# A change to a kernel

A Trainium2 kernel in raw Bass. Each change is traced through the code before it is run; then its result is given, and at the end why.

## The inputs

From the reference program:

~~~python
D_MODEL = 2048
BATCH = 1
SEQ = 256
DEPTH = 2
DEC_BATCH = 8
DEC_SEQ = 8
PAST_LEN = 2048
PAGE_SIZE = 128
N_META = 16
N_EVEN = (DEPTH + 1) // 2
N_ODD = DEPTH // 2
D_A = D_MODEL // 2
H_A = 8
BS_A = D_A // H_A
CONV_A = 4
C_RG = 8.0
D_B = D_MODEL // 2
H_B = 8
DK_B = D_B // H_B
DV_B = D_B // H_B
CHUNK_B = 64
LB_FLOOR = 1e-30
D_C = D_MODEL // 2
GROUP_C = 16
G_C = D_C // GROUP_C
P_C = 64
D_FF = ((8 * D_MODEL // 3 + 127) // 128) * 128
CONV_F = 3
EPS = 1e-6
EVEN_SPLITS = (D_A, D_A, D_B, D_B, D_B, D_B)
EVEN_SPLIT_IDX = tuple(int(v) for v in np.cumsum(EVEN_SPLITS)[:-1])
kernel_name = "hybrid_rglru_hgrn2_s5_convffn_step"
F32 = jnp.float32
~~~

The reference program's inputs, by name, type and shape:

~~~text
x_prompt: float32 [1, 256, 2048]
x_sample: float32 [8, 8, 2048]
state_a_conv: float32 [1, 8, 3, 1024]
state_a_h: float32 [1, 8, 1024]
state_b_S: float32 [1, 8, 8, 128, 128]
state_c_re: float32 [1, 8, 64, 64]
state_c_im: float32 [1, 8, 64, 64]
state_ffn_conv: float32 [2, 8, 2, 5504]
meta_tokens: float32 [16, 2048]
g_mix: float32 [2, 2048]
w_in_e: float32 [1, 2048, 6144]
conv_a_w: float32 [1, 4, 1024]
conv_a_b: float32 [1, 1024]
w_ra: float32 [1, 8, 128, 128]
b_ra: float32 [1, 8, 128]
w_ia: float32 [1, 8, 128, 128]
b_ia: float32 [1, 8, 128]
lam_a: float32 [1, 1024]
lb_logits: float32 [1, 1024]
gn_b: float32 [1, 1024]
w_out_e: float32 [1, 2048, 2048]
w_in_c: float32 [1, 2048, 1024]
lam_re: float32 [1, 64, 64]
lam_im: float32 [1, 64, 64]
log_dt: float32 [1, 64]
bmat_re: float32 [1, 64, 64, 16]
bmat_im: float32 [1, 64, 64, 16]
cmat_re: float32 [1, 64, 16, 64]
cmat_im: float32 [1, 64, 16, 64]
d_skip: float32 [1, 1024]
w_glu_v: float32 [1, 1024, 2048]
w_glu_g: float32 [1, 1024, 2048]
g_ffn: float32 [2, 2048]
w_up: float32 [2, 2048, 5504]
w_gate: float32 [2, 2048, 5504]
conv_f_w: float32 [2, 3, 5504]
conv_f_b: float32 [2, 5504]
w_down: float32 [2, 5504, 2048]
g_final: float32 [2048]
~~~

## The kernel

This version passes the check below. Parts that the changes do not touch are left out, as marked.

~~~python
import numpy as np
import concourse.bass as bass
from concourse import mybir
from contextlib import ExitStack
F32 = mybir.dt.float32
F32R = mybir.dt.float32r
U32 = mybir.dt.uint32
ALU = mybir.AluOpType
ACT = mybir.ActivationFunctionType
ds = bass.ds
P = 128
D = 2048
DC = D // P
META, SEQ = 16, 256
TP = META + SEQ
NS, LS = 8, 8
T = TP + NS * LS
DA = D // 2
HEADS = DA // P
# ... lines 20 to 23 left out
RING = 4
TILE_K = 8
TW = TILE_K * P
PARTS = [(0, 15), (15, 14), (29, 14)]
G5, C5, P5 = 64, 16, 64
# ... lines 29 to 35 stand in the diff
PCH = TP // CH
LEVELS = (0, 1, 2, 4, 8, 16, 32, 64, 128, 256)
NLV = len(LEVELS)
LVR, LVT = 16, NLV + 1
LV_HALF = {5: 1, 6: 2, 7: 4, 8: 5, 9: 7, 10: 8}
LV_END = {4: 0, 6: 3, 8: 6, 10: 9}
DECAYS = {2: (0, 168), 4: (168, 84), 8: (252, 42), 16: (294, 17), 32: (311, 8), 64: (319, 4), 128: (323, 2)}
POOL_HEAD, DVE_HEAD = 9, 12
# ... lines 44 to 53 stand in the diff
                  ("conv_f_w", 258), ("conv_f_b", 86),
                  ("conv_a_w", 32), ("conv_a_b", 8), ("b_ra", 8), ("b_ia", 8), ("lam_a", 8), ("lb", 8),
                  ("gn_b", 8), ("d_skip", 8), ("a_h", 64), ("a_conv", 192)):
# ... lines 57 to 59 left out
class Steps:
    def __init__(self, eng, sem):
        self.eng, self.sem, self.base, self.k, self.i, self.per = eng, sem, 0, 0, None, 0
    def then(self, ins):
        ins.then_inc(self.sem, 1)
        self.k += 1
        if self.i is None:
            self.eng.wait_ge(self.sem, self.base + self.k)
        else:
            self.eng.wait_ge(self.sem, self.i * self.per + (self.base + self.k))
# ... lines 70 to 73 left out
    def need(self, k):
        if self.i is None:
            self.eng.wait_ge(self.sem, self.base + k)
        else:
            self.eng.wait_ge(self.sem, self.i * self.per + (self.base + k))
    def enter(self, i, per, first=0):
        self.base += self.k - first * per
        self.k, self.i, self.per = 0, i, per
    def leave(self, end):
        assert self.k == self.per, (self.k, self.per)
        self.base += end * self.per
        self.k, self.i = 0, None
class Phase:
# ... lines 87 to 93 left out
    def group(self, i, r):
        return i * self.groups + (self.group0 + r)
    def bank(self, r):
# ... lines 97 to 120 left out
STORES_A = len(conv_row_parts(216, 24)) + 2
STORES_F = len(conv_row_parts(774, 86))
STORES_C = 4
def build(nc, a, o):
    PH, _ = plan()
    ctx = ExitStack()
    with ctx:
        def sb(name, shape, dt=F32):
            return ctx.enter_context(nc.sbuf_tensor(name, shape, dt))
        def sem(name):
            return ctx.enter_context(nc.semaphore(name))
# ... lines 132 to 136 left out
        ident = sb("ident", [P, P])
# ... lines 138 to 140 left out
        ssq = sb("ssq", [P, T])
        sq = sb("sq", [P, T])
        hlast = sb("hlast", [P, 1 + NS, HEADS])
        ncva = sb("ncva", [P, 1 + NS, 3, HEADS])
        tiny = sb("tiny", [P, 12, HEADS])
# ... lines 146 to 148 left out
        def place(name, shape, at, dt=F32):
# ... lines 150 to 153 left out
        act, at_h = place("act", [P, 16, 2, T], 0, F32R)
        h, at_u = place("h", [P, DC, 2, T], at_h, F32R)
        def union(at, *items):
            out = []
            for name, shape in items:
                t, at = place(name, shape, at)
                out.append(t)
            return out
# ... lines 162 to 168 left out
        slot_bytes = 2 * T * 4
        sqj, tsq, tss, DG = union(0, ("sqj", [P, 3, 4, D // 4]), ("tsq", [P, 3, 4]), ("tss", [P, 4]), ("DG", [P, 3, P]))
        XC, RT = union(14 * slot_bytes, ("XC", [P, T]), ("RT", [P, T]))
        UPW = 2 + TP + NS * (2 + LS)
        UP, CV, GT, AC, SF, NCF, srow, orow = union(
            at_u, ("UP", [P, UPW]), ("CV", [P, UPW]), ("GT", [P, T]), ("AC", [P, T]),
            ("SF", [P, NS * 2, FFC]), ("NCF", [P, 1 + NS, 2, FFC]), ("srow", [P, 6, P]), ("orow", [P, 7, P]))
# ... lines 176 to 194 stand in the diff
        CTs5 = (CT1, CT2, CT3, CT4)
        GS, VT = union(at_u, ("GS", [P, T]), ("VT", [P, T]))
        yg, yo = union(at_u, ("yg", [P, 2, T]), ("yo", [P, 3, D]))
        wide = [ctx.enter_context(nc.psum_tensor(f"banks{4 * i}", [P, 4, 512], F32)) for i in range(2)]
        bank = [wide[i // 4][:, i % 4, :] for i in range(8)]
        BA = (bank[3], bank[4])
        BM = (bank[5], bank[6])
# ... lines 202 to 209 left out
        evac = sem("evac")
# ... lines 211 to 213 left out
        ms_done = sem("ms_done")
# ... lines 215 to 223 left out
        out_dma = sem("out_dma")
# ... lines 225 to 233 left out
        wr_in, ss_in, s_out = sem("wr_in"), sem("ss_in"), sem("s_out")
        up_in, cv0, cv2, gelu, prod = sem("up_in"), sem("cv0"), sem("cv2"), sem("gelu"), sem("prod")
        sf_in, sf_t, sf_c = sem("sf_in"), sem("sf_t"), sem("sf_c")
# ... lines 237 to 246 stand in the diff
        flat = lambda x: x.rearrange("(c p) -> c p", p=P)
        rowsets = [
            [(a["g_mix"].rearrange("l (c p) -> (l c) p", p=P), 32), (a["g_ffn"].rearrange("l (c p) -> (l c) p", p=P), 32),
             (flat(a["g_final"]), 16)],
# ... lines 251 to 258 left out
        def x_columns(eng, g):
            xp, xsm = a["x_prompt"][0], a["x_sample"].rearrange("s t d -> (s t) d")
            cols = slice(g * (D // 4), (g + 1) * (D // 4))
            for t, r0, r1, src in ((0, 0, META, a["meta_tokens"]), (0, META, P, xp[0:P - META]), (1, 0, P, xp[P - META:2 * P - META]),
                                   (2, 0, META, xp[2 * P - META:SEQ]), (2, META, META + NS * LS, xsm)):
                eng.dma_start(xin[r0:r1, t, cols], src[:, cols]).then_inc(x_in[g], 16)
# ... lines 265 to 276 left out
        def decays(h):
            if h == 1:
                return FM[:, 0:T]
            at, n = DECAYS[h]
# ... lines 281 to 285 left out
        EM_AT = {1: 0, 2: 168, 4: 252, 8: 294, 16: 311, 32: 319, 64: 323}
# ... lines 287 to 289 left out
        def by_block(t):
            prompt = t[:, 0:TP].rearrange("p (c i e) -> p e i c", i=CH // STEP, e=STEP)
            return prompt[:, :, 1:4, :], prompt[:, :, 0, :], t[:, TP:T].rearrange("p (s b e) -> p e b s", b=LS // STEP, e=STEP)
# ... lines 293 to 323 stand in the diff
            for g in (0, 2, 3):
                x_columns(e, g)
            def load(ph, i, j, w, k0, kn, c):
                e.wait_ge(split, ph.tile(i, j) + 1)
                e.dma_start(raw[:, j % RING, 0:kn * P].rearrange("p (k n) -> p k n", k=kn),
                            w[k0 * P:(k0 + kn) * P, ds(c, P)].rearrange("(k p) n -> p k n", p=P)) \
# ... lines 330 to 332 left out
            for j in range(12):
                load(ph, 0, j, a["w_in_e"][0], 8 * (j % 2), 8, columns[j // 2])
                if j == RING - 1:
                    e.dma_start(masks[:], a["c_masks"]).then_inc(rows_in, 16)
                    for q, sets in enumerate(rowsets):
                        r = 0
                        for src, n in sets if q else ():
                            e.dma_start(rows[r:r + n, q, :], src).then_inc(rows_in, 16)
# ... lines 341 to 367 left out
        def _(e):
# ... lines 369 to 478 left out
            first = PH["wout"]
# ... lines 480 to 491 left out
            def store_rows(src, parts, dst_p, dst_s):
                for q, r0, n, whose, to in parts:
                    dst = dst_p if whose == "p" else dst_s
# ... lines 495 to 575 left out
            def poles(b, j):
# ... lines 577 to 586 left out
                if (b, j) == (4, 0):
                    e.wait_ge(t5, 2)
                    for r in range(2):
                        for hb in range(2):
                            for g in range(2):
                                rowsl = slice(g * P5, (g + 1) * P5)
                                src = bank[3 + 2 * r + hb][rowsl].rearrange("p (q g c) -> p q g c", g=2, c=C5)[:, :, g, :]
                                sc.activation(C0[rowsl, r, 16 * hb:16 * hb + 16, :], src, ACT.Copy)
                    e.wait_ge(t5, 3)
                    sc.activation(st5.rearrange("p s r k -> p (s r k)"), bank[2], ACT.Copy).then_inc(c0_made, 1)
# ... lines 597 to 601 left out
            for i in range(4):
                for j in range(4):
# ... lines 604 to 606 left out
                    if (i, j) in BX_COPIED:
                        k = BX_COPIED.index((i, j))
                        for b in range(4):
                            r, hb = b // 2, b % 2
                            e.wait_ge(bt_t, 4 * k + b + 1)
                            sc.activation(BT[:, 4 * hb:4 * hb + 4, k, r, :], bank[2 + b].rearrange("p (j n) -> p j n", j=4),
                                          ACT.Copy).then_inc(bt_c, 1)
            e.wait_ge(bx_used, STEP)
            for g in range(2):
# ... lines 616 to 632 stand in the diff
                    e.wait_ge(act_lo, 16 + FFC + k - YS_RING + 1)
                ys = ys5[:, k % YS_RING]
                for to, x in zip(by_block(ys), blocked(bank[(4 + k) % 8][:, 0:STEP * XW])):
                    order = "p e i c -> p c i e" if len(to.shape) == 4 else "p e c -> p c e"
                    ins = sc.activation(to.rearrange(order), x.rearrange(order), ACT.Gelu_apprx_tanh)
# ... lines 638 to 650 stand in the diff
                    round_tile(ph, i, j)
                    if j % 2:
                        e.wait_ge(used, ph.tile(i, j) + 1 + CREDIT)
                        sc.activation(GS[:], bank[j][:, 0:T], ACT.Sigmoid).then_inc(gsig, 1)
# ... lines 655 to 665 stand in the diff
            for c in range(DC):
                e.wait_ge(y_t, c + 1)
                sc.activation(yo[:, 0:2, c * P:(c + 1) * P], bank[c % 2][:, 0:256].rearrange("p (a n) -> p a n", a=2), ACT.Copy)
                sc.activation(yo[0:64, 2, c * P:(c + 1) * P], bank[c % 2][0:64, 256:384], ACT.Copy).then_inc(y_c, 1)
                if c % 4 == 3:
                    c0, c1 = (c - 3) * P, (c + 1) * P
                    e.wait_ge(y_c, c + 1)
                    e.dma_start(o["y_prompt"][0, 0:P, c0:c1], yo[:, 0, c0:c1]).then_inc(out_dma, 16)
                    e.dma_start(o["y_prompt"][0, P:2 * P, c0:c1], yo[:, 1, c0:c1]).then_inc(out_dma, 16)
                    e.dma_start(o["y_sample"].rearrange("s t d -> (s t) d")[:, c0:c1], yo[0:64, 2, c0:c1]).then_inc(out_dma, 16)
            e.wait_ge(out_dma, 16 * (STORES_A + 2 * STORES_F + STORES_C + 12))
            e.wait_ge(s_out, 32 * HEADS + 16)
        @block.gpsimd
        def _(e):
            gp = nc.gpsimd
            st = Steps(e, pchain)
            def square(xc):
                st.then(gp.tensor_tensor(sq[:], xc, xc, ALU.mult))
                gp.tensor_tensor(ssq[:], ssq[:], sq[:], ALU.add).then_inc(ssq_added, 1)
            e.wait_ge(once, 1)
            e.wait_ge(rows_t, 9)
            with e.Fori(0, HEADS) as i:
                n = i + 1
                e.dma_start(WR[:, 0, :], a["w_ra"][0, ds(i, 1)].rearrange("a k n -> k (a n)")).then_inc(wr_in, 16)
                e.dma_start(WR[:, 1, :], a["w_ia"][0, ds(i, 1)].rearrange("a k n -> k (a n)")).then_inc(wr_in, 16)
# ... lines 691 to 695 left out
                e.wait_ge(evac, PH["head"].group(i, 1) + 1 + BANK_CREDIT)
                e.wait_ge(inter, i + 1)
                gp.tensor_tensor(QF[:], Q[:], FM[:], ALU.mult).then_inc(lv_ready, 1)
                for s in range(1, NLV - 1):
                    h, cols = LEVELS[s], level_cols(LEVELS[s])
                    e.wait_ge(lv_done, i * NLV + (s + 1))
                    by = lambda k: decays(h)[:, k:cols // h:2].unsqueeze(2).to_broadcast([P, cols // (2 * h), h])
# ... lines 703 to 708 left out
                    if s == 5:
# ... lines 710 to 712 left out
                        ends = st.mark(gp.tensor_tensor(FE[:], f, ones[:, 0:NS], ALU.mult))
# ... lines 714 to 719 left out
                gp.tensor_tensor(TVM[0:80], TV[0:80, 2:3, :].to_broadcast([80, NS, P]),
                                 M8[0:80].unsqueeze(2).to_broadcast([80, NS, P]), ALU.mult).then_inc(tvm, 1)
# ... lines 722 to 724 left out
                gp.tensor_tensor(IG[:, 1:T], IG[:, 1:T], RT[:, 1:T], ALU.mult).then_inc(b_ready, 1)
                st.leave(HEADS)
            def squares(ph, groups, norm):
                e.wait_ge(ms_done, norm)
                st.then(gp.memset(ssq[:], 0.0))
                with e.Fori(0, ph.bodies) as i:
                    st.enter(i, 2)
                    for r in range(2):
                        e.wait_ge(evac, ph.group(i, groups[r]) + 1 + BANK_CREDIT)
# ... lines 734 to 736 left out
            def load_past(l):
                src = a["state_ffn_conv"][l].rearrange("s r (c p) -> (s r c) p", p=P)
                for q in range(6):
                    w = min(P, 688 - q * P)
                    e.dma_start(srow[0:w, q, :], src[q * P:q * P + w]).then_inc(sf_in, 16)
# ... lines 742 to 745 left out
            e.wait_ge(ms_done, 2)
# ... lines 747 to 749 left out
            for r, n in enumerate(("bmat_re", "bmat_im")):
                e.dma_start(Bn[:, r], a[n][0].rearrange("(q g) p c -> (g p) q c", g=2)).then_inc(in5, 16)
            for r, n in enumerate(("cmat_re", "cmat_im")):
                e.dma_start(CN[:, r], a[n][0].rearrange("(j g) c p -> (g c) j p", g=8)).then_inc(in5, 16)
# ... lines 754 to 777 stand in the diff
            gp.memset(U5[:], 0.0).then_inc(u5_zero, 1)
            st.then(gp.memset(BX[:], 0.0))
            for g in range(2):
                rowsl = slice(g * P5, (g + 1) * P5)
                ins = gp.tensor_copy(diagonal(BX, g), B2[rowsl].rearrange("p r (j q) c -> p (r j) q c", q=4))
            ins.then_inc(bx_made, 1)
# ... lines 784 to 814 stand in the diff
        @block.vector
        def _(e):
# ... lines 817 to 824 left out
            def lo_of_x(c, g, hn):
                e.wait_ge(h_hi, hn)
                hi = part(h, c, 0).bitcast(F32)
                v.scalar_tensor_tensor(out=part(h, c, 1), in0=one(X, c), scalar=prm[:, ds(c + g, 1)], in1=hi,
                                       op0=ALU.mult, op1=ALU.subtract).then_inc(h_lo, 1)
            def norm_inverse(n):
                e.wait_ge(ms_done, n + 1)
# ... lines 832 to 834 left out
            v.memset(tiny[:, 11, 0:1], 0.0).then_inc(split, CREDIT)
            v.memset(tiny[:, 11, 1:2], 0.0).then_inc(used, CREDIT)
            v.memset(tiny[:, 11, 2:3], 0.0).then_inc(evac, BANK_CREDIT)
            v.memset(tiny[:, 11, 3:4], 0.0).then_inc(inter, 1)
            v.memset(tiny[:, 11, 4:5], 0.0).then_inc(s_done, NS)
            v.memset(tiny[:, 11, 5:6], 0.0).then_inc(s_out, 16)
# ... lines 841 to 843 left out
            for w in EM_AT:
                n = P // (2 * w)
                at = EM_AT[w]
# ... lines 847 to 906 left out
            def head(i, ended):
                n = i + 1
                def level(s):
                    h, src = LEVELS[s], BA[s % 2]
# ... lines 911 to 1030 left out
            first = PH["wout"]
# ... lines 1032 to 1108 left out
            def ffn(l, gnext, norm_next):
                for p, (f0, n) in enumerate(PARTS):
# ... lines 1111 to 1161 left out
                    end = last and l == 1
# ... lines 1163 to 1179 left out
            for i in range(ph.bodies):
                for j in range(4):
                    split_tile(ph, i, j)
                    if i == 0 and j == 1:
                        norm_inverse(NORMS["win"])
                        e.wait_ge(out_dma, 16 * (STORES_A + STORES_F))
                    if j % 2:
                        multiplied(ph, i, j)
                        e.wait_ge(u5_zero, 1)
# ... lines 1189 to 1252 stand in the diff
            for u in range(4):
# ... lines 1254 to 1261 stand in the diff
            ph = PH["glu"]
            with e.Fori(0, ph.bodies) as i:
                st.enter(i, 2)
                for j in range(4):
                    split_tile(ph, i, j)
                    if j % 2:
# ... lines 1268 to 1270 left out
                        v.tensor_tensor(one(X, c), one(X, c), VT[:], ALU.add).then_inc(evac, 2)
# ... lines 1272 to 1281 left out
        def _(e):
            pe = nc.tensor
            def tile(ph, i, j, kn, x, b, first, last, halfway=None, t0=0, before_last=None):
                e.wait_ge(split, ph.tile(i, j) + 1 + CREDIT)
                slot, out = j % RING, bank[b][:, t0:T]
# ... lines 1287 to 1352 left out
            def head(i, ended):
                n = i + 1
                for j in range(12):
# ... lines 1356 to 1362 left out
                    half = None
                    if j in LV_HALF:
                        half = lambda: level(i, LV_HALF[j])
                    elif j == 0 and ended:
                        half = lambda: keys_turned(i - 1)
# ... lines 1368 to 1435 left out
            for t in range(8):
                half = None
                if t == 0:
                    half = lambda: keys_turned(HEADS - 1)
                if t == 1:
                    half = lambda: end_of(HEADS - 1, 5)
# ... lines 1442 to 1458 left out
            def last_turned(l, qs):
                flat = NCF.rearrange("p s r f -> p (s r f)")
# ... lines 1461 to 1556 left out
            def win(i, first=False):
                for j in range(4):
# ... lines 1559 to 1562 left out
                    tile(ph, i, j, 8, from_h(8 * (j % 2)), ph.bank(j // 2), j % 2 == 0, j % 2 == 1)
                    if first and j == 1:
                        mean_squares(NORMS["win"])
                    if (i, j) in BX_TURNED:
                        tables(BX_TURNED.index((i, j)))
# ... lines 1568 to 1595 stand in the diff
                    e.wait_ge(ends5, k // 2 + 1)
# ... lines 1597 to 1612 stand in the diff
                for j in range(4):
                    free(ph, i, j)
# ... lines 1615 to 1620 stand in the diff
            past_turned(1, range(4, 6))
            with e.Fori(5, 8) as i:
                glu(i)
# ... lines 1624 to 1655 left out
~~~

## The check

Each version is built for the chip and then run in the instruction-level simulator with its race detector on. The run must end, and the outputs must be finite and agree with the reference within bounds. A version can fail by a data race, a semaphore race, a deadlock, NaN or inf, wrong values, a read of memory that it has not written, or a refusal by the build. The simulator fills memory that was never written with NaN and refuses most reads of bytes that still belong to an earlier tile.

## Change 1, to the kernel above

~~~diff
--- before.py
+++ after.py
@@ -29,7 +29,7 @@
 PAIRS = G5 // 2
 CH = 16
 STEP = 4
-BLK = 2 + CH + NS
+BLK = 1 + CH + NS
 XW = STEP * BLK
 QUARTER = PAIRS // 4
 DEAD = META - 2
@@ -44,10 +44,10 @@
 CREDIT = 4
 BANK_CREDIT = 3
 WOUT_BANK = (0, 1, 2, 4)
-YS_RING = 3
+YS_RING, SPREAD_RING = 3, 3
 BX_TURNED = [(0, 3), (1, 3), (2, 2), (3, 1)]
 BX_COPIED = [(1, 0), (2, 0), (2, 3), (3, 2)]
-POWERS = (1, 2, 3, 4, 8, 12, 16)
+POWERS = (1, 2, 3, 4, 8, 12, 16, 32, 48)
 COL = {}
 _n = 0
 for _name, _w in (("g_mix", 32), ("g_ffn", 32), ("g_final", 16),
@@ -176,19 +176,24 @@
         BT, BX, st5 = union(0, ("BT", [P, 8, STEP, 2, P]), ("BX", [P, 2, 8, P]), ("st5", [P, NS, 2, PAIRS]))
         cq, = union(14 * slot_bytes, ("cq", [P, PAIRS, C5]))
         cp, = union(at_u + 11424, ("cp", [P, PAIRS, C5]))
-        m0, m1 = union(0, ("m0", [P, 2, 16 * (1 + CH + NS)]), ("m1", [P, 2, 16 * (1 + CH + NS)]))
-        SC, cm5, fin5, ys5, sp5 = union(
-            8 * slot_bytes, ("SC", [P, PCH, 2, PAIRS]), ("cm5", [P, 2, 2, PAIRS]), ("fin5", [P, 1 + NS, 2, PAIRS]),
-            ("ys5", [P, YS_RING, T]), ("sp5", [P, 2, 2, 3, CH, QUARTER]))
-        cpq, = union(4 * 16 * P * STEP, ("cpq", [P, 2, 2, PAIRS, C5]))
-        xs, CT3, CT4 = union(at_h, ("xs", [P, 2, PAIRS, XW]), ("CT3", [P, 8, 2, P]), ("CT4", [P, 8, 2, P]))
+        m0, m1 = union(0, ("m0", [P, 2, QUARTER * BLK]), ("m1", [P, 2, QUARTER * BLK]))
+        SCt, g0, g1 = union(8 * slot_bytes, ("SCt", [P, 2, PAIRS, PCH]), ("g0", [P, 2, 3, 4, PAIRS]), ("g1", [P, 2, 3, 4, PAIRS]))
+        ys5, = union(8 * slot_bytes + 4352, ("ys5", [P, YS_RING, T]))
+        CT3, = union(4 * 16 * P * STEP, ("CT3", [P, 8, 2, P]))
+        xs, CT4, SC, fin5 = union(at_h, ("xs", [P, 2, PAIRS, XW]), ("CT4", [P, 8, 2, P]), ("SC", [P, PCH, 2, PAIRS]),
+                                  ("fin5", [P, 1 + NS, 2, PAIRS]))
+        cpq, = union(at_h + 4 * (2 * PAIRS * XW + 16 * P), ("cpq", [P, 2, 2, PAIRS, C5]))
+        io5o, = union(4 * 16 * P * STEP, ("io5o", [2 * PAIRS, 9, P]))
         U5, K5 = union(at_u, ("U5", [P, 8, STEP * XW]), ("K5", [P, STEP, 8, 2 * C5]))
+        sp5, = union(at_u, ("sp5", [P, SPREAD_RING, 2, QUARTER, 4, CH]))
+        sq5, = union(at_u + 4 * 8 * STEP * XW, ("sq5", [P, 2, QUARTER, 3, CH]))
         bp, bq = union(at_u + 4 * 8 * STEP * XW, ("bp", [P, PAIRS, C5]), ("bq", [P, PAIRS, C5]))
-        io5o, = union(at_u + 4096, ("io5o", [2 * PAIRS, 9, P]))
+        A64 = ncva.rearrange("p s r c -> p (s r c)")[:, 0:3 * PAIRS].rearrange("p (k q) -> p k q", k=3)
         at_f = at_u + 18080
-        CT1, CT2, C0, B2, AP5, eye5, tw5 = union(
+        CT1, CT2, C0, B2, AP5, eye5 = union(
             at_f, ("CT1", [P, 8, 2, P]), ("CT2", [P, 8, 2, P]), ("C0", [P, 2, PAIRS, C5]), ("B2", [P, 2, PAIRS, C5]),
-            ("AP5", [P, 3, len(POWERS), PAIRS]), ("eye5", [P, 2 * C5]), ("tw5", [P, 2, PAIRS]))
+            ("AP5", [P, 3, len(POWERS), PAIRS]), ("eye5", [P, 2 * C5]))
+        tw5, = union(at_u + 11424, ("tw5", [P, 2, PAIRS]))
         r5, CN, io5, Bn = union(at_f, ("r5", [PAIRS, 16, P]), ("CN", [P, 2, 8, P5]), ("io5", [2 * PAIRS, NS, P]),
                                 ("Bn", [P, 2, PAIRS, C5]))
         CX, = union(at_f, ("CX", [P, 2, 8, P]))
@@ -237,10 +242,11 @@
         nc_t, nc_c, nc_v = sem("nc_t"), sem("nc_c"), sem("nc_v")
         in5, a5v, a5a, t5, x5, x5a, x5v, st_in = (sem(n) for n in ("in5", "a5v", "a5a", "t5", "x5", "x5a", "x5v", "st_in"))
         a_made, b2_made, cx_made, c0_made, ap_made, ct_made = (sem(n) for n in ("a_made", "b2_made", "cx_made", "c0_made", "ap_made", "ct_made"))
+        ct4_zero, ct4_made = sem("ct4_zero"), sem("ct4_made")
         u5_zero, bx_made, bx_used, bt_t, bt_c, k_spread, k_made = (
             sem(n) for n in ("u5_zero", "bx_made", "bx_used", "bt_t", "bt_c", "k_spread", "k_made"))
-        scan5, carried, ends5, spread5, fin_made, fs_t, fs_c, y_made, y5g = (
-            sem(n) for n in ("scan5", "carried", "ends5", "spread5", "fin_made", "fs_t", "fs_c", "y_made", "y5g"))
+        scan5, kconv, quarters, fourth, carried, ends5, spread5, fin_made, fs_t, fs_c, y_made, y5g = (
+            sem(n) for n in ("scan5", "kconv", "quarters", "fourth", "carried", "ends5", "spread5", "fin_made", "fs_t", "fs_c", "y_made", "y5g"))
         gsig = sem("gsig")
         yg_done, y_t, y_c = sem("yg_done"), sem("y_t"), sem("y_c")
         block = ctx.enter_context(nc.Block())
@@ -293,31 +299,31 @@
         def blocked(t):
             steps = t.rearrange("p (e x) -> p e x", e=STEP)
             late = steps[:, :, 0:3 * BLK].rearrange("p e (i x) -> p e i x", x=BLK)
-            return (late[:, :, :, 1:1 + PCH], steps[:, :, 3 * BLK:3 * BLK + PCH],
-                    steps[:, :, BLK:3 * BLK].rearrange("p e (b x) -> p e b x", x=BLK)[:, :, :, 1 + PCH:1 + PCH + NS])
+            return (late[:, :, :, 0:PCH], steps[:, :, 3 * BLK:3 * BLK + PCH],
+                    steps[:, :, BLK:3 * BLK].rearrange("p e (b x) -> p e b x", x=BLK)[:, :, :, PCH:BLK])
         def diagonal(t, g):
             return t.rearrange("p a b (q g c) -> p (a b) q g c", q=4, g=2)[g * P5:(g + 1) * P5, :, :, g, :]
         def power(k, plane):
             return AP5[:, plane, k, :].unsqueeze(2).to_broadcast([P, PAIRS, C5])
-        def times_power(eng, st, src, k, r, first, second, out):
-            other = 2 * r if out is BX else 2 - 2 * r
-            eng.tensor_tensor(first, src[:, r], power(k, 1), ALU.mult)
-            st.then(eng.tensor_tensor(second, src[:, 1 - r], power(k, other), ALU.mult))
-        def into_blocks(eng, r, first, second, out):
+        def times_power(eng, st, src, k, r, first, second, planes, j0=0, j1=8):
+            q = slice(4 * j0, 4 * j1)
+            eng.tensor_tensor(first, src[:, r, q], power(k, 1)[:, q], ALU.mult)
+            st.then(eng.tensor_tensor(second, src[:, 1 - r, q], power(k, planes[r])[:, q], ALU.mult))
+        def into_blocks(eng, first, second, plane):
             for g in range(2):
                 rowsl = slice(g * P5, (g + 1) * P5)
-                plane = out[:, r] if out is BX else out[:, :, r, :]
                 to = plane.rearrange("p j (q g c) -> p j q g c", q=4, g=2)[rowsl, :, :, g, :]
                 view = lambda t: t[rowsl].rearrange("p (j q) c -> p j q c", q=4)
                 ins = eng.tensor_tensor(to, view(first), view(second), ALU.add)
             return ins
+        OF_B, OF_C = (0, 2), (2, 0)
         def take_x(copy, j):
-            src = wide[j % 2]
+            src = wide[(j + 1) % 2]
             dst = xs[:, :, 4 * j:4 * j + 4, :].rearrange("p r q x -> p q r x")
             x = src[:, :, 0:2 * XW].rearrange("p q (r x) -> p q r x", r=2)
-            copy(dst[:, :, :, BLK:BLK + 1 + PCH], x[:, :, :, 0:1 + PCH])
+            copy(dst[:, :, :, BLK:BLK + PCH], x[:, :, :, 0:PCH])
             copy(dst[:, :, :, 2 * BLK:XW], x[:, :, :, BLK:3 * BLK])
-            return copy(dst[:, :, :, 0:BLK], x[:, :, :, 3 * BLK - 1:XW - 1])
+            return copy(dst[:, :, :, 0:BLK], x[:, :, :, 3 * BLK:XW])
         @block.sync
         def _(e):
             e.dma_start(ident[:], a["c_ident"]).then_inc(consts_in, 16)
@@ -616,17 +622,22 @@
                 ins = sc.activation(K5.rearrange("p k j n -> p (k j) n")[:, :, g * C5:(g + 1) * C5],
                                     bank[6].rearrange("p (m c) -> p m c", c=C5), ACT.Copy, scale=masks[:, g:g + 1])
             ins.then_inc(k_spread, 1)
-            for j in (0, 2, 4, 5, 6, 7):
+            for j in range(8):
                 e.wait_ge(x5, j + 1)
                 take_x(lambda to, x: sc.activation(to, x, ACT.Copy), j).then_inc(x5a, 1)
-            e.wait_ge(scan5, 2)
+            e.wait_ge(scan5, 4)
             sc.activation(fin5[:, 1:1 + NS].rearrange("p s r q -> p r q s"), xs[:, :, :, XW - NS:XW], ACT.Copy)
+            e.wait_ge(quarters, 1)
+            sc.activation(SCt[:, :, :, 0:PCH:4], SC[:, 0:PCH:4].rearrange("p c r q -> p r q c"), ACT.Copy).then_inc(fourth, 1)
+            sc.activation(fin5[:, 0], SC[:, PCH - 1], ACT.Copy).then_inc(fin_made, 1)
+            e.wait_ge(kconv, 1)
             e.wait_ge(carried, 1)
-            sc.activation(fin5[:, 0], SC[:, PCH - 1], ACT.Copy).then_inc(fin_made, 1)
-            for u in range(4):
+            e.wait_ge(fourth, 1)
+            def ends(u):
                 q = slice(u * QUARTER, (u + 1) * QUARTER)
-                sc.activation(xs[:, :, q, 3 * BLK + 1:3 * BLK + PCH], SC[:, 0:PCH - 1, :, q].rearrange("p c r q -> p r q c"),
-                              ACT.Copy).then_inc(ends5, 1)
+                sc.activation(sp5[:, u % SPREAD_RING, :, :, 3, :], SCt[:, :, q, 0:CH], ACT.Copy).then_inc(ends5, 1)
+            for u in range(SPREAD_RING):
+                ends(u)
             for k in range(8):
                 e.wait_ge(y_made, k + 1)
                 if k >= YS_RING:
@@ -638,13 +649,8 @@
                 ins.then_inc(y5g, 1)
                 e.wait_ge(y5g, k + 1)
                 sc.activation(act[:, k, 0, :], ys, ACT.Copy).then_inc(act_hi, 1)
-            for s in range(9):
-                e.wait_ge(fs_t, s + 1)
-                sc.activation(io5o[:, s, :], BM[s % 2][0:2 * PAIRS, 0:P], ACT.Copy).then_inc(fs_c, 1)
-            e.wait_ge(fs_c, 9)
-            for r, (np_, ns_) in enumerate((("p_c_re", "s_c_re"), ("p_c_im", "s_c_im"))):
-                e.dma_start(o[np_][0, 0].rearrange("(q g) p -> q (g p)", g=2), io5o[32 * r:32 * r + 32, 0, :]).then_inc(out_dma, 16)
-                e.dma_start(o[ns_][0].rearrange("s (q g) p -> q s (g p)", g=2), io5o[32 * r:32 * r + 32, 1:9, :]).then_inc(out_dma, 16)
+                if k == 1:
+                    ends(3)
             ph = PH["glu"]
             def glu(i):
                 for j in range(4):
@@ -655,11 +661,19 @@
                         hi_of_x(ph, i, j, COL["g_ffn"] + DC, i * 2 + j // 2)
             with e.Fori(0, 4) as i:
                 glu(i)
+            for s in range(9):
+                e.wait_ge(fs_t, s + 1)
+                sc.activation(io5o[:, s, :], BM[s % 2][0:2 * PAIRS, 0:P], ACT.Copy).then_inc(fs_c, 1)
+            e.wait_ge(fs_c, 9)
+            for r, (np_, ns_) in enumerate((("p_c_re", "s_c_re"), ("p_c_im", "s_c_im"))):
+                e.dma_start(o[np_][0, 0].rearrange("(q g) p -> q (g p)", g=2), io5o[32 * r:32 * r + 32, 0, :]).then_inc(out_dma, 16)
+                e.dma_start(o[ns_][0].rearrange("s (q g) p -> q s (g p)", g=2), io5o[32 * r:32 * r + 32, 1:9, :]).then_inc(out_dma, 16)
             past_copied(1, range(0, 4))
             glu(4)
             past_copied(1, range(4, 6))
             with e.Fori(5, 8) as i:
                 glu(i)
+            e.wait_ge(out_dma, 16 * (STORES_A + STORES_F + STORES_C))
             ffn(1, None)
             norm_root(NORMS["final"])
             e.wait_ge(out_dma, 16 * (STORES_A + 2 * STORES_F + STORES_C))
@@ -754,24 +768,27 @@
             for r, n in enumerate(("state_c_re", "state_c_im")):
                 e.dma_start(io5[32 * r:32 * r + 32], a[n][0].rearrange("s (q g) p -> q s (g p)", g=2)).then_inc(in5, 16)
             e.wait_ge(a_made, 1)
-            def pole_product(n, a, b):
-                re, im = AP5[:, 1], AP5[:, 2]
-                gp.tensor_tensor(tw5[:, 0], re[:, a], re[:, b], ALU.mult)
-                st.then(gp.tensor_tensor(tw5[:, 1], im[:, a], im[:, b], ALU.mult))
-                st.then(gp.tensor_tensor(re[:, n], tw5[:, 0], tw5[:, 1], ALU.subtract))
-                gp.tensor_tensor(tw5[:, 0], re[:, a], im[:, b], ALU.mult)
-                st.then(gp.tensor_tensor(tw5[:, 1], im[:, a], re[:, b], ALU.mult))
-                st.then(gp.tensor_tensor(im[:, n], tw5[:, 0], tw5[:, 1], ALU.add))
-            for n, (a5, b5) in enumerate(((0, 0), (1, 0), (1, 1), (3, 3), (4, 3), (4, 4))):
-                pole_product(n + 1, a5, b5)
+            def pole_product(to, a, b):
+                gp.tensor_tensor(tw5[:, 0], a[0], b[0], ALU.mult)
+                st.then(gp.tensor_tensor(tw5[:, 1], a[1], b[1], ALU.mult))
+                st.then(gp.tensor_tensor(to[0], tw5[:, 0], tw5[:, 1], ALU.subtract))
+                gp.tensor_tensor(tw5[:, 0], a[0], b[1], ALU.mult)
+                st.then(gp.tensor_tensor(tw5[:, 1], a[1], b[0], ALU.mult))
+                st.then(gp.tensor_tensor(to[1], tw5[:, 0], tw5[:, 1], ALU.add))
+            at = lambda n: (AP5[:, 1, n], AP5[:, 2, n])
+            for n, (a5, b5) in enumerate(((0, 0), (1, 0), (1, 1), (3, 3), (4, 3), (4, 4), (6, 6), (7, 6))):
+                pole_product(at(n + 1), at(a5), at(b5))
+            pole_product((A64[:, 1], A64[:, 2]), at(7), at(7))
             st.then(gp.tensor_scalar(AP5[:, 0], AP5[:, 2], -1.0, None, ALU.mult))
+            st.then(gp.tensor_scalar(A64[:, 0], A64[:, 2], -1.0, None, ALU.mult))
             gp.tensor_copy(tw5[:, 0], AP5[:, 1, 0]).then_inc(ap_made, 1)
+            e.wait_ge(ap_made, 1)
             e.wait_ge(c0_made, 1)
             for n, to in ((1, CT1), (2, CT2)):
                 st.then(gp.memset(to[:], 0.0))
                 for r in range(2):
-                    times_power(gp, st, C0, n - 1, r, cp[:], cq[:], to)
-                    st.then(into_blocks(gp, r, cp, cq, to))
+                    times_power(gp, st, C0, n - 1, r, cp[:], cq[:], OF_C)
+                    st.then(into_blocks(gp, cp, cq, to[:, :, r, :]))
             squares(PH["down02"], (0, 1), 2)
             e.wait_ge(evac, PH["win"].group(0, 0) + BANK_CREDIT)
             e.wait_ge(out_dma, 16 * (STORES_A + STORES_F))
@@ -784,31 +801,30 @@
             e.wait_ge(bx_made, 1)
             ip, iq = (BT[:, :, STEP - 1, r, 0:4 * C5].rearrange("p j (q c) -> p j q c", q=4) for r in range(2))
             for k in range(1, STEP):
-                times_power(gp, st, B2, k - 1, 0, bp[:], bq[:], BX)
+                times_power(gp, st, B2, k - 1, 0, bp[:], bq[:], OF_B)
                 gp.tensor_tensor(ip, B2[:, 1].rearrange("p (j q) c -> p j q c", q=4), power(k - 1, 1).rearrange("p (j q) c -> p j q c", q=4), ALU.mult)
                 st.then(gp.tensor_tensor(iq, B2[:, 0].rearrange("p (j q) c -> p j q c", q=4),
                                          power(k - 1, 2).rearrange("p (j q) c -> p j q c", q=4), ALU.mult))
                 e.wait_ge(bx_used, k)
-                into_blocks(gp, 0, bp, bq, BX)
+                into_blocks(gp, bp, bq, BX[:, 0])
                 for g in range(2):
                     rowsl = slice(g * P5, (g + 1) * P5)
                     to = BX[:, 1].rearrange("p j (q g c) -> p j q g c", q=4, g=2)[rowsl, :, :, g, :]
                     ins = gp.tensor_tensor(to, ip[rowsl], iq[rowsl], ALU.add)
                 ins.then_inc(bx_made, 1)
                 e.wait_ge(bx_made, k + 1)
+            e.wait_ge(bx_used, STEP)
+            e.wait_ge(ms_done, 3)
+            for j0 in (0, 4):
+                first, second = (t[:, 0:16 * C5].rearrange("p (q c) -> p q c", c=C5) for t in (sq, ssq))
+                for r in range(2):
+                    times_power(gp, st, C0, 2, r, first, second, OF_C, j0, j0 + 4)
+                    st.then(into_blocks(gp, first, second, CT3[:, j0:j0 + 4, r, :]))
+            gp.memset(sq[:, 0:1], 0.0).then_inc(ct_made, 1)
             e.wait_ge(evac, PH["glu"].group(0, 0) + BANK_CREDIT)
-            gp.tensor_copy(xs[:, :, :, BLK + 1 + PCH:2 * BLK], st5.rearrange("p s r q -> p r q s")).then_inc(st_in, 1)
-            e.wait_ge(bx_used, STEP)
-            for n, to in ((3, CT3), (4, CT4)):
-                gp.memset(to[:], 0.0)
-                for r in range(2):
-                    times_power(gp, st, C0, n - 1, r, cpq[:, r, 0], cpq[:, r, 1], to)
-                for r in range(2):
-                    ins = into_blocks(gp, r, cpq[:, r, 0], cpq[:, r, 1], to)
-                ins.then_inc(ct_made, 1)
-                e.wait_ge(ct_made, n - 2)
+            gp.tensor_copy(xs[:, :, :, BLK + PCH:2 * BLK], st5.rearrange("p s r q -> p r q s")).then_inc(st_in, 1)
+            gp.memset(CT4[:], 0.0).then_inc(ct4_zero, 1)
             e.wait_ge(y_made, 8)
-            e.wait_ge(out_dma, 16 * (STORES_A + STORES_F + STORES_C))
             load_past(1)
             squares(PH["glu"], (1, 3), 3)
             squares(PH["down12"], (0, 1), 4)
@@ -1189,64 +1205,86 @@
                         for to, x, y in zip(blocked(U5[:, i * 2 + j // 2, :]), by_block(bank[ph.bank(j // 2)]), by_block(rs)):
                             ins = v.tensor_tensor(to, x, y, ALU.mult)
                         ins.then_inc(evac, 1)
+            e.wait_ge(ap_made, 1)
+            for r in range(2):
+                times_power(v, st, C0, 3, r, cpq[:, r, 0], cpq[:, r, 1], OF_C)
+            e.wait_ge(ct4_zero, 1)
+            for r in range(2):
+                ins = into_blocks(v, cpq[:, r, 0], cpq[:, r, 1], CT4[:, :, r, :])
+            ins.then_inc(ct4_made, 1)
             e.wait_ge(k_spread, 1)
             for j in range(8):
                 ins = v.scalar_tensor_tensor(out=K5[:, 0, j, :], in0=eye5[:], scalar=col("d_skip", j), in1=K5[:, 0, j, :],
                                              op0=ALU.mult, op1=ALU.add)
             ins.then_inc(k_made, 1)
-            for j in (1, 3):
-                e.wait_ge(x5, j + 1)
-                take_x(v.tensor_copy, j).then_inc(x5v, 1)
-            def scan_half(half):
-                q = slice(16 * half, 16 * half + 16)
+            e.wait_ge(ct4_made, 1)
+            e.wait_ge(st_in, 1)
+            def complex_step(prod0, prod1, re, ims, prev):
+                v.tensor_tensor(prod0, re, prev, ALU.mult)
+                st.then(v.tensor_tensor(prod1[:, ::-1], ims[:, ::-1], prev, ALU.mult))
+                st.then(v.tensor_tensor(prod0, prod0, prod1, ALU.add))
+            def scan_quarter(u):
+                q = slice(u * QUARTER, (u + 1) * QUARTER)
+                e.wait_ge(x5a, 2 * u + 2)
                 for i in range(1, 4):
                     n = PCH if i == 1 else PCH + NS
-                    prev, cur = (xs[:, :, q, BLK * k + 1:BLK * k + 1 + n] for k in (i - 1, i))
-                    A0 = AP5[:, 1:2, 3, q].unsqueeze(3).to_broadcast([P, 2, 16, n])
-                    A1 = AP5[:, 0::2, 3, q].unsqueeze(3).to_broadcast([P, 2, 16, n])
-                    m = lambda t: t[:, :, 0:16 * n].rearrange("p r (q c) -> p r q c", c=n)
-                    v.tensor_tensor(m(m0), A0, prev, ALU.mult)
-                    st.then(v.tensor_tensor(m(m1)[:, ::-1], A1[:, ::-1], prev, ALU.mult))
-                    st.then(v.tensor_tensor(m(m0), m(m0), m(m1), ALU.add))
+                    prev, cur = (xs[:, :, q, BLK * k:BLK * k + n] for k in (i - 1, i))
+                    A0 = AP5[:, 1:2, 3, q].unsqueeze(3).to_broadcast([P, 2, QUARTER, n])
+                    A1 = AP5[:, 0::2, 3, q].unsqueeze(3).to_broadcast([P, 2, QUARTER, n])
+                    m = lambda t: t[:, :, 0:QUARTER * n].rearrange("p r (q c) -> p r q c", c=n)
+                    complex_step(m(m0), m(m1), A0, A1, prev)
                     if i < 3:
                         st.then(v.tensor_tensor(cur, cur, m(m0), ALU.add))
                     else:
-                        e.wait_ge(x5, 8)
                         v.tensor_tensor(SC[:, :, :, q].rearrange("p c r q -> p r q c"), cur[:, :, :, 0:PCH], m(m0)[:, :, :, 0:PCH], ALU.add)
                         v.tensor_tensor(cur[:, :, :, PCH:n], cur[:, :, :, PCH:n], m(m0)[:, :, :, PCH:n], ALU.add).then_inc(scan5, 1)
-                        e.wait_ge(scan5, half + 1)
-            e.wait_ge(st_in, 1)
-            e.wait_ge(x5v, 2)
-            e.wait_ge(x5a, 2)
-            scan_half(0)
-            e.wait_ge(x5a, 6)
-            scan_half(1)
-            with e.Fori(0, PCH - 1) as i:
-                st.enter(i, 3)
-                end = lambda c: SC[:, ds(c, 1)].rearrange("p a r q -> p r (a q)")
-                v.tensor_tensor(cm5[:, 0], AP5[:, 1:2, 6, :].to_broadcast([P, 2, PAIRS]), end(i), ALU.mult)
-                st.then(v.tensor_tensor(cm5[:, 1, ::-1], AP5[:, 0::2, 6, :][:, ::-1], end(i), ALU.mult))
-                st.then(v.tensor_tensor(cm5[:, 0], cm5[:, 0], cm5[:, 1], ALU.add))
-                st.then(v.tensor_tensor(end(i + 1), end(i + 1), cm5[:, 0], ALU.add))
-                st.leave(PCH - 1)
-            v.memset(tiny[:, 11, 6:7], 0.0).then_inc(carried, 1)
-            e.wait_ge(ct_made, 2)
+                        e.wait_ge(scan5, u + 1)
+            for u in range(4):
+                scan_quarter(u)
+            e.wait_ge(x5, 8)
+            group = SC[:, 1:PCH].rearrange("p (g m) r q -> p r g m q", m=4)
+            four = [P, 2, 4, PAIRS]
+            for m in range(1, 4):
+                complex_step(g0[:, :, 0], g1[:, :, 0], AP5[:, 1:2, 6, :].unsqueeze(2).to_broadcast(four),
+                             AP5[:, 0::2, 6, :].unsqueeze(2).to_broadcast(four), group[:, :, :, m - 1, :])
+                st.then(v.tensor_tensor(group[:, :, :, m, :], group[:, :, :, m, :], g0[:, :, 0], ALU.add))
+            for g in range(4):
+                complex_step(g0[:, :, 0, 0], g1[:, :, 0, 0], A64[:, 1:2, :].to_broadcast([P, 2, PAIRS]), A64[:, 0::2, :], SC[:, 4 * g])
+                ins = v.tensor_tensor(SC[:, 4 * g + 4], SC[:, 4 * g + 4], g0[:, :, 0, 0], ALU.add)
+                if g < 3:
+                    st.then(ins)
+            ins.then_inc(quarters, 1)
+            e.wait_ge(quarters, 1)
+            full = [P, 3, 4, PAIRS]
+            enters = lambda r: SC[:, 0:CH:4, r, :].unsqueeze(1).to_broadcast(full)
+            by = lambda plane: AP5[:, plane, 6:9, :].unsqueeze(2).to_broadcast(full)
+            for r in range(2):
+                v.tensor_tensor(g0[:, r], by(1), enters(r), ALU.mult)
+                ins = v.tensor_tensor(g1[:, r], by(2 * r), enters(1 - r), ALU.mult)
+            st.then(ins)
+            flat = lambda t: t.rearrange("p r m g q -> p (r m g q)")
+            st.then(v.tensor_tensor(flat(g0), flat(g0), flat(g1), ALU.add))
+            for r in range(2):
+                ins = v.tensor_tensor(SCt[:, r, :, 1:PCH].rearrange("p q (g m) -> p m g q", m=4)[:, 0:3],
+                                      SC[:, 1:PCH, r, :].rearrange("p (g m) q -> p m g q", m=4)[:, 0:3], g0[:, r], ALU.add)
+            ins.then_inc(carried, 1)
+            e.wait_ge(carried, 1)
+            e.wait_ge(fourth, 1)
+            e.wait_ge(kconv, 1)
             def spread(u):
-                q = slice(u * QUARTER, (u + 1) * QUARTER)
-                full = [P, 3, CH, QUARTER]
+                q, slot = slice(u * QUARTER, (u + 1) * QUARTER), sp5[:, u % SPREAD_RING]
+                if u >= SPREAD_RING:
+                    e.wait_ge(y_made, 2 * (u - SPREAD_RING) + 2)
+                full = [P, QUARTER, 3, CH]
+                S = lambda r: SCt[:, r, q, 0:CH].unsqueeze(2).to_broadcast(full)
+                A = lambda plane: AP5[:, plane, 3:6, q].rearrange("p i q -> p q i").unsqueeze(3).to_broadcast(full)
                 for r in range(2):
-                    S = lambda k: SC[:, 0:CH, k, q].unsqueeze(1).to_broadcast(full)
-                    A = lambda plane: AP5[:, plane, 3:6, q].unsqueeze(2).to_broadcast(full)
-                    v.tensor_tensor(sp5[:, r, 0], A(1), S(r), ALU.mult)
-                    ins = v.tensor_tensor(sp5[:, r, 1], A(2 * r), S(1 - r), ALU.mult)
+                    v.tensor_tensor(slot[:, r, :, 0:3, :], A(1), S(r), ALU.mult)
+                    ins = v.tensor_tensor(sq5[:, r], A(2 * r), S(1 - r), ALU.mult)
                 st.then(ins)
-                for r in range(2):
-                    ins = v.tensor_tensor(sp5[:, r, 0], sp5[:, r, 0], sp5[:, r, 1], ALU.add)
-                st.then(ins)
-                for r in range(2):
-                    to = xs[:, r, q, 0:3 * BLK].rearrange("p q (i x) -> p i x q", x=BLK)[:, :, 2:2 + CH, :]
-                    ins = v.tensor_tensor(to, to, sp5[:, r, 0], ALU.add)
-                ins.then_inc(spread5, 1)
+                both = slot[:, :, :, 0:3, :].rearrange("p r q i c -> p (r q) i c")
+                v.tensor_tensor(both, both, sq5.rearrange("p r q i c -> p (r q) i c"), ALU.add).then_inc(spread5, 1)
+                e.wait_ge(spread5, u + 1)
             def y_lo(k):
                 e.wait_ge(act_hi, 16 + FFC + k + 1)
                 v.tensor_tensor(act[:, k, 1, :], ys5[:, k % YS_RING], act[:, k, 0, :].bitcast(F32), ALU.subtract).then_inc(act_lo, 1)
@@ -1254,8 +1292,6 @@
                 if u == 3:
                     y_lo(0)
                     y_lo(1)
-                if u:
-                    e.wait_ge(spread5, u)
                 spread(u)
             for k in range(2, 8):
                 y_lo(k)
@@ -1568,28 +1604,40 @@
             win(0, True)
             for i in range(1, ph.bodies):
                 win(i)
-            e.wait_ge(evac, PH["glu"].group(0, 0) + BANK_CREDIT)
+            e.wait_ge(evac, PH["glu"].group(0, 0) + BANK_CREDIT - 2)
             e.wait_ge(bt_c, 4 * STEP)
             e.wait_ge(k_spread, 1)
             for j in range(8):
-                if j == 2 or j in (4, 5, 6, 7):
-                    e.wait_ge(x5a, {2: 1, 4: 2, 5: 2, 6: 3, 7: 4}[j])
-                if j in (3, 5):
-                    e.wait_ge(x5v, j // 2)
+                if j == 1:
+                    e.wait_ge(evac, PH["glu"].group(0, 0) + BANK_CREDIT)
+                if j >= 2:
+                    e.wait_ge(x5a, j - 1)
                 for r in range(2):
                     for t in range(STEP):
                         for q in range(4):
-                            ins = pe.matmul(wide[j % 2][:, q, r * XW:(r + 1) * XW], BT[32 * q:32 * q + 32, j, STEP - 1 - t, r, :],
+                            ins = pe.matmul(wide[(j + 1) % 2][:, q, r * XW:(r + 1) * XW], BT[32 * q:32 * q + 32, j, STEP - 1 - t, r, :],
                                             U5[32 * q:32 * q + 32, j, t * XW:(t + 1) * XW], start=t == 0, stop=t == STEP - 1)
                 ins.then_inc(x5, 1)
             e.wait_ge(k_made, 1)
-            e.wait_ge(x5a, 6)
+            e.wait_ge(x5a, 8)
+            YB = lambda k: bank[(4 + k) % 8]
             for j in range(8):
                 for t in range(STEP):
                     for q in range(4):
-                        pe.matmul(bank[(4 + j) % 8][32 * q:32 * q + 32, t * XW:STEP * XW], K5[32 * q:32 * q + 32, t, j, :],
-                                  U5[32 * q:32 * q + 32, j, 0:(STEP - t) * XW], start=t == 0, stop=False)
-            e.wait_ge(ct_made, 2)
+                        ins = pe.matmul(YB(j)[32 * q:32 * q + 32, t * XW:STEP * XW], K5[32 * q:32 * q + 32, t, j, :],
+                                        U5[32 * q:32 * q + 32, j, 0:(STEP - t) * XW], start=t == 0, stop=False)
+            ins.then_inc(kconv, 1)
+            def read_out(k, t, r, q, out, states, stop):
+                return pe.matmul(out, CTs5[t][:, k, r, 32 * q:32 * q + 32], states, start=False, stop=stop)
+            e.wait_ge(ct_made, 1)
+            e.wait_ge(ct4_made, 1)
+            for k in range(8):
+                if k % 2 == 0:
+                    e.wait_ge(scan5, k // 2 + 1)
+                for t in range(STEP):
+                    for r in range(2):
+                        for q in range(4):
+                            read_out(k, t, r, q, YB(k)[32 * q:32 * q + 32, t * XW:t * XW + 3 * BLK], xs[:, r, 4 * k + q, 0:3 * BLK], False)
             for k in range(8):
                 if k % 2 == 0:
                     e.wait_ge(spread5, k // 2 + 1)
@@ -1597,16 +1645,10 @@
                 for t in range(STEP):
                     for r in range(2):
                         for q in range(4):
-                            ins = pe.matmul(bank[(4 + k) % 8][32 * q:32 * q + 32, t * XW:(t + 1) * XW],
-                                            CTs5[t][:, k, r, 32 * q:32 * q + 32], xs[:, r, 4 * k + q, 0:XW], start=False,
-                                            stop=t == STEP - 1 and r == 1)
+                            out = YB(k)[32 * q:32 * q + 32, t * XW:(t + 1) * XW].rearrange("p (i x) -> p i x", x=BLK)[:, :, 1:PCH]
+                            ins = read_out(k, t, r, q, out, sp5[:, k // 2 % SPREAD_RING, r, 4 * (k % 2) + q],
+                                           t == STEP - 1 and r == 1)
                 ins.then_inc(y_made, 1)
-            e.wait_ge(y5g, 3)
-            e.wait_ge(fin_made, 1)
-            for s in range(9):
-                if s >= 2:
-                    e.wait_ge(fs_c, s - 1)
-                pe.transpose(BM[s % 2][0:2 * PAIRS, 0:P], fin5[:, s].rearrange("p r q -> p (r q)"), ident[:]).then_inc(fs_t, 1)
             e.wait_ge(act_lo, 16 + FFC + 8)
             ph = PH["glu"]
             def glu(i):
@@ -1615,6 +1657,12 @@
                     tile(ph, i, j, 8, from_act(0), j, True, True, None, DEAD)
             with e.Fori(0, 4) as i:
                 glu(i)
+            e.wait_ge(fin_made, 1)
+            for s in range(9):
+                if s >= 2:
+                    e.wait_ge(fs_c, s - 1)
+                pe.transpose(BM[s % 2][0:2 * PAIRS, 0:P], fin5[:, s].rearrange("p r q -> p (r q)"), ident[:]).then_inc(fs_t, 1)
+            e.wait_ge(fs_c, 9)
             e.wait_ge(sf_in, 16 * 6 * 2)
             past_turned(1, range(0, 4))
             glu(4)
~~~

### Trace

1. The diff, in order.
- `BLK` 26→25, so `XW` is 100. `SPREAD_RING` is 3 and `POWERS` gains 32 and 48.
- Overlays: m0/m1, SCt, g0/g1, ys5, CT3, xs, CT4, SC, fin5, cpq, io5o, sp5, sq5, A64 (in ncva) and tw5 move or are new.
- Semaphores ct4_zero, ct4_made, kconv, quarters and fourth.
- Helpers `blocked`, `times_power`, `into_blocks`, `take_x`.
- ScalarE: all eight x copies, fin5, quarter copies into SCt, `ends`; the state stores move behind `glu(3)`.
- GpSimd: pole products with A64, CT3 in sq/ssq scratch without a memset, CT4 zeroing; one out_dma wait removed.
- VectorE: CT4, quarter scans, carry in groups of four, a new spread.
- TensorE: early x matmul, split read-out, transposes after `glu(3)`.

2. Bytes. T=336, slot_bytes=2688, at_h=43008, at_u=86016. From 0: m0/m1 0..3200; SCt 21504..25856; g0 ..28928; g1 ..32000; ys5 25856..29888; CT3 32768..40960; io5o 32768..37376. From at_h: xs 0..25600, CT4 ..33792, SC ..38144, fin5 ..40448; cpq 33792..41984, inside 43008. From at_u: U5 0..12800, K5 ..16896, sp5 0..12288, sq5 12800..15872, tw5 at 11424. The at_f union grows by 768−256=512 bytes; its arena's total is in left-out lines and the growth is small.

3. Does the layout still match with BLK 25? U5 blocks 0,1,2 hold i=1,2,3 and block 3 holds i=0; samples lie at 17:25 of blocks 1 and 2. `take_x` sends x block 0 to xs block 1 (0:17), blocks 1,2 to xs blocks 2,3, and x block 3 to xs block 0. The gap xs 42:50 is filled by `st5`. All xs columns are written before the scan, which waits `st_in` and `x5a` 2u+2. `fin5` reads 92:100, the finished samples. The layout closes.

4. X matmuls. j=0 writes `wide[1]`, after evac falls two groups short of complete; j=1 writes `wide[0]` after all groups. Can j=0 hit a bank still being read? `bt_c` 16 frees 2..5 and `k_spread` frees 6. `ph.bank` is left out, so the last win groups' banks cannot be printed; the full wait before banks 0-3 is the visible guard, and no shown line puts them in 4-7. U5[0] belongs to the first group, done. For j=2, `x5a>=1` covers the copy of j=0; j=7 needs 6, the copy of j=5. ScalarE's xs writes over h follow `x5`, and matmuls complete in program order by the Trainium skill's TensorE page, so h is read out.

5. CT3 has lost its memset. Who writes its off-diagonal bytes? BX is exactly 32768..40960 and was cleared by `gp.memset(BX[:], 0.0)`. Both are sixteen 128-column blocks with the same (q g c) diagonal, and every BX update writes only the diagonal. cq at 37632 was used before that memset on the same queue. `bx_used` STEP precedes the CT3 writes, and both j0 halves cover all eight j. The zeros survive.

6. Scratch for CT3: 16*16=256 floats fit in sq and ssq (336). `ms_done>=3` is the same condition `squares(PH["glu"], ..., 3)` uses before its reset. Each `times_power` and `into_blocks` is followed by a `then`. `OF_C=(2,0)` equals the old 2−2r.

7. CT4: VectorE writes cpq in h after its own last win evacuation, hence after TensorE read h. It waits `ct4_zero` before the blocks and `ct4_made` before SC reuses cpq. GpSimd reaches `ct4_zero` behind its waits on bx_used, ms_done and evac, none of which depends on CT4. No cycle there.

8. Poles: products give 2,3,4,8,12,16,32,48; A64 is entry 7 squared, 64. A64 takes 96 of ncva's 216 floats. tw5 lies in srow (11424..14496): could layer 0's past still be there? The product waits `a_made` from VectorE; the exact place of `past_copied(0)` is left out, and no printed line shows a later reader.

9. Quarter scan. m0/m1 overlay only BT j=0 (4096 bytes), read before `x5a` 2. i=1 uses n=17, preserving the state in block 1; i=2,3 use 25. Every product pair is waited for, and `scan5` is waited at u+1 before m0 is rewritten.

10. Carry. SC[1:17] forms 4 groups of 4; m=1..3 multiplies by A^16; then SC[4g+4] gains A^64·SC[4g] for g=0..3, ending at SC[16]. Remaining entries 4g+1..4g+3 gain A^16, A^32, A^48 times SC[4g]. ScalarE copies 0,4,8,12,16 into SCt, VectorE writes the other twelve: disjoint elements, all 17 written. Both only read SC after `quarters`. g0/g1/SCt overlay BT after `x5>=8`. The flat add covers 768 contiguous elements on both sides. Operand shapes stay at three free dims.

11. Spread. `kconv` follows the last K5/U5 matmul; both writers of sp5 and the writer of sq5 wait for it. Slot u=0: rows 0:3 are A^4, A^8, A^12 times S, row 3 is S. Output blocks 0..2 are i=1..3 and block 3 is i=0, columns 1:17, 4×16 against 4×16. u=3 reuses slot 0: VectorE waits `y_made` 2, ScalarE issues `ends(3)` after k=1. TensorE k=6 waits `spread5` 4 and `ends5` 4. For k=3 ScalarE needs `y_lo(0)`, which follows spread(2) and act_hi for k=0. The ring has no cycle.

12. Read-out. Local states xs 0:75 feed output columns 0:75 of each t, after `scan5` k//2+1; carried states add later. The convolution's t=0 start covers 0:400 per quadrant; all later matmuls have start False, so the bits stay set. Banks (4+k)%8 are free by `x5a>=8`.

13. Late work. fin5 lies in h chunks 14 and 15; `glu(0..3)` writes chunks 0..7, and TensorE transposes before glu(4). BM banks 5,6 are released since act_lo reached all eight. `fs_c` 9 precedes past_turned. io5o overlays CT3, whose readers finished, and act slots 12,13; ScalarE waits the 4 stores before ffn(1). `load_past` does not conflict with io5o, and `y_made` 8 frees sp5 under srow. ys5 reuses g0/g1 only after `spread(0)`.

14. Nothing fails in the printed lines. The riskiest access is CT3 without its own memset, closed by BX's zeroed identical block pattern and `bx_used`; the early bank write and tw5's place rest partly on unseen lines. The forecast is a pass.

Verdict before the run: it passes the check (chance of passing: 80 in 100).

### Result

The version read memory that it had not written, or went out of bounds.

~~~text
RuntimeError: Attempt to read data for sbuf tensor CT3_106 (id: 77) accessed memory that's potentially conflicting with
  - BX_96 (line 150, 
~~~

## Trying a fix

The message, cut after "(line 150, ", refuses a read of CT3_106 because bytes in it still belong to BX_96. CT3 starts at 4*16*P*STEP = 32768, just past BT, so its 8192 bytes are exactly BX's. The change dropped `gp.memset(to[:], 0.0)` for CT3. `into_blocks` then writes only the (q g c) diagonal of each 128-column block, while `read_out` takes 32 columns on all 128 partitions. The other half of each slice was last written as BX. Step 5 saw the surviving zeros but missed their owner. CT3 must write all its bytes after BX's last reader, so its memset goes behind GpSimd's `bx_used` STEP wait. CT1, CT2, CT4 and U5 have their own memsets; xs, SCt, sp5 and fin5 are written throughout in the printed lines.

~~~diff
--- before.py
+++ after.py
@@ -815,4 +815,5 @@
                 e.wait_ge(bx_made, k + 1)
             e.wait_ge(bx_used, STEP)
+            st.then(gp.memset(CT3[:], 0.0))
             e.wait_ge(ms_done, 3)
             for j0 in (0, 4):
~~~

The memset gives all 8192 bytes to CT3 before the diagonal writes; `st.then` completes it first, and `ct_made` still follows both. BX's readers are done at `bx_used` STEP. No space is added; the one extra step only advances GpSimd's relative count. The carry, spread and late state transposes may not have run before the refusal, so a second fault could still show there, also through left-out lines. A pass is likelier than not. Chance of passing: 77 in 100.

The patched version passed the check.

The pass confirms that a `CT3` memset behind `bx_used` STEP answers the refusal, and that the carry, spread and late transposes meet the check. It does not show that a chip needs the memset, since no run on one is shown. By the code's layout it rewrites zeros with zeros off the diagonal, and `into_blocks` overwrites the diagonal afterwards, so it gives `CT3` its own write and only quiets the check. The lines that raise `bx_used` are left out; that the readers of `BX` are done at STEP rests on the printed waits and on the pass. The patch gives up the saved memset.

## Why change 1 failed

The deciding rule is the check's own: most reads of bytes that still belong to an earlier tile are refused, whatever value they hold. Before the change, the loop over `CT3` and `CT4` ran `gp.memset(to[:], 0.0)` on each, so no reader met a foreign byte. By the code's layout a chip would find zeros there, since each `BX` rewrite touches the same diagonal; no chip run is shown.

The trace in hindsight. Step 5 stopped short. It saw that "CT3 has lost its memset", matched the two layouts correctly, and closed with "The zeros survive". That settles the value, not the owner. The check's text states the ownership rule, and the printed `union` line gives `CT3` its own tensor. Setting the half written by `into_blocks` beside the full-partition operand of `read_out` would have shown the failure.

Step 14 named this as the riskiest access, then closed it with the same value argument. Its sentence "Nothing fails in the printed lines" is false, and so is its forecast of a pass.

Two smaller counts in the trace hold. Step 8 counts 96 of 216 floats in `ncva` correctly, since 9·3·8 = 216. Step 13 places `fin5` in h chunks 14 and 15: its bytes 38144 to 40448 past `at_h`, at 2688 per chunk, lie in those two.

To carry over. When a change makes an overlaid tensor rely on values that an earlier tensor left there, check that every byte read was written under the reading tensor's own name, or that the name is a view of the earlier tensor.
